# A change to a kernel

A Trainium2 kernel in raw Bass. Each change is traced through the code before it is run; then its result is given, and at the end why.

## The inputs

From the reference program:

~~~python
D_MODEL = 1024
BATCH = 1
SEQ = 256
DEPTH = 2
D_MIX = D_MODEL
D_ATTN = D_MIX // 2
D_CONV = D_MIX - D_ATTN
N_HEADS = 4
QK_NOPE = 128
QK_ROPE = 64
V_HEAD = D_ATTN // N_HEADS
Q_LORA = 256
KV_LORA = 128
CONV_WIDTH = 3
D_IN = Q_LORA + KV_LORA + QK_ROPE + 3 * D_CONV
ROPE_BASE = 10000.0
Q_BLOCK = 128
D_FF = 2816
N_EXPERTS = 8
TOP_K = 2
D_FF_EXPERT = 3584
N_DENSE = (DEPTH + 1) // 2
N_MOE = DEPTH // 2
RMS_EPS = 1e-6
LN_EPS = 1e-5
DEEPNORM_ALPHA = (2 * DEPTH) ** 0.25
DEEPNORM_BETA = (8 * DEPTH) ** -0.25
ADA_INIT_SCALE = 0.1
kernel_name = "hybrid_mla_shortconv_moe_deepnorm_adaln"
_drawn_inputs = setup_inputs
def setup_inputs(seed: int = 0) -> dict:
    key = jax.random.key(seed)
    ks = iter(jax.random.split(key, 32))
    nrm = lambda shape, std: jax.random.normal(next(ks), shape, jnp.float32) * std
    gain = lambda shape: 1.0 + nrm(shape, 0.01)
    L = DEPTH
    x = nrm((BATCH, SEQ, D_MODEL), 1.0)
    c = nrm((BATCH, D_MODEL), 1.0)
    positions = (jnp.arange(SEQ, dtype=jnp.int32)[None, :]
                 + jax.random.randint(next(ks), (BATCH, 1), 0, 1024, dtype=jnp.int32))
    b_ada = nrm((L, 6, D_MODEL), 0.01)
    b_ada = b_ada.at[:, 2].add(1.0).at[:, 5].add(1.0).reshape(L, 6 * D_MODEL)
    return {
        "x": x,
        "c": c,
        "positions": positions,
        "w_in": nrm((L, D_MODEL, D_IN), D_MODEL ** -0.5),
        "q_norm_g": gain((L, Q_LORA)),
        "kv_norm_g": gain((L, KV_LORA)),
        "w_uq": nrm((L, Q_LORA, N_HEADS * (QK_NOPE + QK_ROPE)), Q_LORA ** -0.5),
        "w_ukv": nrm((L, KV_LORA, N_HEADS * (QK_NOPE + V_HEAD)), KV_LORA ** -0.5),
        "conv_w": nrm((L, CONV_WIDTH, D_CONV), CONV_WIDTH ** -0.5),
        "mix_norm_g": gain((L, D_MIX)),
        "w_o": nrm((L, D_MIX, D_MODEL), D_MIX ** -0.5 * DEEPNORM_BETA),
        "w_ada": nrm((L, D_MODEL, 6 * D_MODEL), D_MODEL ** -0.5 * ADA_INIT_SCALE),
        "b_ada": b_ada,
        "ln1_g": gain((L, D_MODEL)),
        "ln1_b": nrm((L, D_MODEL), 0.01),
        "ln2_g": gain((L, D_MODEL)),
        "ln2_b": nrm((L, D_MODEL), 0.01),
        "ffn_w_gate": nrm((N_DENSE, D_MODEL, D_FF), D_MODEL ** -0.5),
        "ffn_w_up": nrm((N_DENSE, D_MODEL, D_FF), D_MODEL ** -0.5),
        "ffn_w_down": nrm((N_DENSE, D_FF, D_MODEL), D_FF ** -0.5 * DEEPNORM_BETA),
        "moe_router_w": nrm((N_MOE, D_MODEL, N_EXPERTS), D_MODEL ** -0.5),
        "moe_router_b": nrm((N_MOE, N_EXPERTS), 0.01),
        "moe_w_gate": nrm((N_MOE, N_EXPERTS, D_MODEL, D_FF_EXPERT), D_MODEL ** -0.5),
        "moe_w_up": nrm((N_MOE, N_EXPERTS, D_MODEL, D_FF_EXPERT), D_MODEL ** -0.5),
        "moe_w_down": nrm((N_MOE, N_EXPERTS, D_FF_EXPERT, D_MODEL), D_FF_EXPERT ** -0.5 * DEEPNORM_BETA),
    }
def setup_inputs(seed=0):
    import zlib
    import numpy as np
    out = dict(_drawn_inputs(seed))
    spreads = {}
    factors = {'q_norm_g': 6.894,
     'kv_norm_g': 8.0,
     'mix_norm_g': 8.0,
     'ln1_g': 2.713,
     'ln2_g': 3.415,
     'moe_router_b': 31.567,
     'ln2_b': 2.863}
    for name, (base, spread) in spreads.items():
        noise = np.random.default_rng([zlib.crc32(name.encode()), seed]).standard_normal(out[name].shape)
        drawn = base * np.exp(spread * noise) if base else spread * noise
        out[name] = __import__('jax').numpy.asarray(drawn.astype(out[name].dtype))
    for name, factor in factors.items():
        out[name] = (out[name] * factor).astype(out[name].dtype)
    return out
~~~

## The kernel

This version passes the check below. Parts that the changes do not touch are left out, as marked.

~~~python
from contextlib import ExitStack
import numpy as np
import concourse.bass as bass
from concourse import mybir
F32 = mybir.dt.float32
F32R = mybir.dt.float32r
I32 = mybir.dt.int32
ALU = mybir.AluOpType
ACT = mybir.ActivationFunctionType
AX_X = mybir.AxisListType.X
P = 128
D = 1024
KC = D // P
T = 256
TT = T // P
# ... lines 16 to 22 left out
FF = 2816
FF_STEPS = FF // 256
E = 8
FE = 3584
E_STEPS = FE // 512
# ... lines 28 to 37 left out
UNIT = 1024
SRING = 4
# ... lines 40 to 46 stand in the diff
         ("ln1_g", KC), ("ln1_b", KC), ("ln2_g", KC), ("ln2_b", KC))
PRM_AT = {name: L * sum(rows for _, rows in SMALL[:n]) for n, (name, _) in enumerate(SMALL)}
PRM = L * sum(rows for _, rows in SMALL)
PRM_LOADS = len(SMALL)
# ... lines 51 to 56 stand in the diff
BANK7 += [("ssq_conv", 1), ("ada", 1, 5, 0), ("ada", 1, 5, 1), ("ssq_attn", 1)]
ADA_ORDER = [("ada", l, n) for l in range(L) for n in range(2 * VECS)]
FF_ADA = [("ada", 0, 10), ("ada", 0, 11)] + [("ada", 1, n) for n in range(FF_STEPS - 2)]
EARLY = 4
MIX_ADA = (((5, 6), (7, 8), (9,)), ((), (9, 10), (11,)))
def split2pi():
# ... lines 63 to 66 left out
        parts.append(part)
        rest -= part
# ... lines 69 to 75 stand in the diff
    with ExitStack() as ctx:
        def sb(name, shape, dt=F32, stack=ctx):
            return stack.enter_context(nc.sbuf_tensor(name, shape, dt))
        sems = {}
        def sem(name):
            sems[name] = ctx.enter_context(nc.semaphore(name))
            return sems[name]
        ps = ctx.enter_context(nc.psum_tensor("ps", [P, 8, 512], F32))
# ... lines 84 to 87 left out
        x_sb = sb("x_sb", [P, TT, D])
        yv = sb("yv", [P, TT, D])
        h_t = sb("h_t", [P, KC, T])
# ... lines 91 to 93 left out
        gate2 = sb("gate2", [P, D])
# ... lines 95 to 98 left out
        ident = sb("ident", [P, P])
        ones = sb("ones", [P, P])
        causal = sb("causal", [P, P])
        before = sb("before", [P, P])
# ... lines 103 to 106 left out
        c_act = sb("c_act", [P, KC])
# ... lines 108 to 173 left out
        h_hi = sb("h_hi", [P, KC, T], F32R, ff)
        h_lo = sb("h_lo", [P, KC, T], F32R, ff)
# ... lines 176 to 180 left out
        sel_t = h_lo[:, 0:2, P:T]
        y_hi = (h_hi[:, 0:4, P:T], h_hi[:, 4:8, P:T])
        y_lo = (hid_hi, hid_lo)
        ff.close()
        moe_acc, x_res, x_out = x_sb, ada_acc, x_sb
# ... lines 186 to 191 left out
        unit_hi, unit_lo, unit_used = sem("unit_hi"), sem("unit_lo"), sem("unit_used")
# ... lines 193 to 195 left out
        dve_order, act_order = sem("dve_order"), sem("act_order")
        bank7_full, bank7_free = sem("bank7_full"), sem("bank7_free")
        c_ready, angles, trig_ready = sem("c_ready"), sem("angles"), sem("trig_ready")
        xn_ready, fold_ready = sem("xn_ready"), sem("fold_ready")
        x_ready, xt_mm, ht_ready = sem("x_ready"), sem("xt_mm"), sem("ht_ready")
        ht2_ready, h_hi_ready, h_lo_ready = sem("ht2_ready"), sem("h_hi_ready"), sem("h_lo_ready")
# ... lines 202 to 215 left out
        attn_mm, attn_sq, attn_scaled, ya_mm = sem("attn_mm"), sem("attn_sq"), sem("attn_scaled"), sem("ya_mm")
# ... lines 217 to 222 left out
        sel_ready, selt_mm, selt_ready = sem("sel_ready"), sem("selt_mm"), sem("selt_ready")
        xg_mm, xg_ready, xg_hi_ready, xg_lo_ready = (sem("xg_mm"), sem("xg_ready"), sem("xg_hi_ready"),
# ... lines 225 to 231 stand in the diff
        def strip_src(l, n):
            vec, kh = n // 2, n % 2
            return a["w_ada"][l][kh * 512:(kh + 1) * 512, vec * D:(vec + 1) * D].rearrange("(c p) n -> p c n", p=P)
        def win_src(l, lo, hi):
            return a["w_in"][l][:, lo:hi].rearrange("(c p) n -> p c n", p=P)
# ... lines 237 to 247 left out
        for l in range(L):
# ... lines 249 to 265 left out
            if l == 0:
                for s in range(FF_STEPS + 1):
                    if s < FF_STEPS:
                        cols = slice(s * 256, (s + 1) * 256)
# ... lines 270 to 276 stand in the diff
                        rows = slice((s - 1) * 256, s * 256)
                        end = ff_first_unit(s) + 6 if s < FF_STEPS else FF_UNITS
                        loads.append((("dn", s - 1), [
                            (0, 2048, 2, a["ffn_w_down"][0][rows, :].rearrange("(c p) n -> p c n", p=P))],
# ... lines 281 to 283 left out
        for n, (name, parts, _) in enumerate(loads):
# ... lines 285 to 288 left out
        def slot_of(name):
            return raw[place_of[name]][:, :]
        def low_of(name):
            return low[place_of[name]][:, :]
        def wait_load(eng, name):
            eng.wait_ge(slot_full[place_of[name]], full_at[name])
# ... lines 295 to 301 left out
        for j in range(E_STEPS + 1):
            if j < E_STEPS:
                e_loads += [("g", j), ("u", j)]
# ... lines 305 to 310 stand in the diff
                return ht_ready, HT[v] + c + 1
            if c in ACT_C:
                return ht_ready, HT[v] + (8 if v else 4 * t) + ACT_C.index(c) + 1
            return ht2_ready, HT2[v] + (0 if v else 4 * t) + DVE_C.index(c) + 1
        def side(h, b):
            return h[:, 4 * b:4 * b + 4, P:T]
# ... lines 317 to 323 left out
        def _(sp):
            sp.dma_start(c_col[:, :], a["c"].rearrange("a (k p) -> p (a k)", p=P),
                         allow_slow_non_contiguous=True).then_inc(c_loaded, 16)
            for n, (name, parts, _) in enumerate(loads):
                if n >= RING:
                    s, value = loads[n - RING][2]
                    sp.wait_ge(s, value)
# ... lines 331 to 337 stand in the diff
                for m, (kind, j) in enumerate(e_loads):
# ... lines 339 to 341 left out
                    else:
                        sp.wait_ge(unit_used, i * E_UNITS + (FF_UNITS + 4 * (m - RING + 1)))
# ... lines 344 to 364 left out
            for t in range(TT):
                for half in range(2):
                    cols = slice(half * 512, (half + 1) * 512)
# ... lines 368 to 371 left out
        def _(pool):
# ... lines 373 to 387 left out
            pool.affine_select(out=causal[:, :], in_=causal[:, :], compare_op=ALU.is_ge, fill=MASKED,
# ... lines 389 to 394 stand in the diff
            def link(ins):
                count[0] += 1
                ins.then_inc(act_order, 1)
                act.wait_ge(act_order, count[0])
            def ada_init(k):
                if k >= 2:
                    act.wait_ge(bank7_full, bank7(("ada", (k - 2) // VECS, (k - 2) % VECS,
                                                   1 if (k - 2) % VECS in GATES else 0)) + 1)
                act.activation(ada_acc[:, k % 2, :], ada_bias[:, :], ACT.Copy, scale=ident[:, k:k + 1]).then_inc(ada_set, 1)
            def drain_ada(l, vec, part=0):
# ... lines 405 to 417 left out
            def modulate(v, l, row, last, t):
                if v == 0:
                    act.wait_ge(bank7_free, bank7(last) + 1)
                    shift, scale = modc[:, l, row, :], modc[:, l, row + 1, :]
                else:
                    act.wait_ge(fold_ready, v)
                    shift, scale = modf[:, v, 0, :], modf[:, v, 1, :]
# ... lines 425 to 438 stand in the diff
            def ln_rows(k):
                if k >= 1:
                    act.wait_ge(x_ready, TT * k)
                for dst, src in ((ln_g, a[f"ln{k % 2 + 1}_g"]), (ln_b, a[f"ln{k % 2 + 1}_b"])):
                    act.dma_start(dst[:, :], src[k // 2:k // 2 + 1, :].to_broadcast([P, D])).then_inc(ln_loaded, 16)
            act.wait_ge(bias_zero, 1)
            act.dma_start(ada_bias[0:L * VECS, :], a["b_ada"].rearrange("l (v n) -> (l v) n", n=D)).then_inc(bias_loaded, 16)
# ... lines 446 to 463 left out
            def mixer(l):
# ... lines 465 to 533 left out
                act.activation(p_t0[:, :, 0:P], ps[:, 0, :].rearrange("p (h q) -> p h q", h=HEADS), ACT.Copy).then_inc(pt_ready, 1)
                act.wait_ge(pt_mm, 3 * l + 3)
                act.activation(p_t1[:, :, :], ps[:, 3, :].rearrange("p (h q) -> p h q", h=HEADS), ACT.Copy).then_inc(pt_ready, 1)
# ... lines 537 to 542 left out
                act.activation(gstd[:, 1, :], ps[:, 7, 0:TT], ACT.Sqrt, scale=1.0 / 512,
# ... lines 544 to 551 stand in the diff
                act.wait_ge(hid_done, s + 1)
                if s >= 1:
                    act.wait_ge(unit_used, ff_first_unit(s + 1))
                act.activation(hid_hi[:, :].rearrange("p (f n) -> p f n", f=4), hid, ACT.Copy).then_inc(hid_hi_ready, 1)
            def ff_unit(name, lo, u):
                if lo == 0:
                    wait_load(act, name)
                if u >= SRING:
                    act.wait_ge(unit_used, u - SRING + 1)
                act.activation(w_hi[:, u % SRING, :], slot_of(name)[:, lo:lo + UNIT], ACT.Copy).then_inc(unit_hi, 1)
            def drain_ff_ada(i):
                l, n = FF_ADA[i][1:]
# ... lines 564 to 580 stand in the diff
                    if s >= 1:
# ... lines 582 to 609 left out
            def gathered(i):
# ... lines 611 to 614 left out
                e.then_inc(xg_ready, 1)
                act.wait_ge(xg_ready, i + 1)
                act.activation(xg_hi[:, 0:KC // 2, :], xg[:, 0:KC // 2, :], ACT.Copy).then_inc(xg_hi_ready, 1)
            gathered(0)
# ... lines 619 to 625 stand in the diff
                if not head:
                    gathered(i)
                for k in range(HEAD if head else 0, E_UNITS):
                    moe_hi(i, k)
                    for what, j in after.get(k, ()):
                        if what == "silu":
                            act.wait_ge(unit_used, i * E_UNITS + (FF_UNITS + moe_first_unit(j) + 4))
                            act.wait_ge(hid_done, i * E_STEPS + (FF_STEPS + j))
                            act.activation(sil[:, :], ps[:, GATE_BANKS[j % 2], :], ACT.Silu).then_inc(silu_done, 1)
                        elif what == "rows":
                            ln_rows(j)
                        else:
                            act.wait_ge(hidt_mm, i * E_STEPS + (j + 1))
                            act.activation(hid_hi[:, :], ps[:, 2, :], ACT.Copy).then_inc(hid_hi_ready, 1)
                if tail:
                    gathered(i + 1)
                    moe_hi(i + 1, 0)
                    moe_hi(i + 1, 1)
                act.wait_ge(unit_used, i * E_UNITS + (FF_UNITS + E_UNITS))
                for half in range(2):
                    act.activation(y_hi[half], ps[:, 3 + half, :].rearrange("p (f n) -> p f n", f=4), ACT.Copy).then_inc(y_ready, 1)
                if tail:
                    moe_hi(i + 1, 2)
                    moe_hi(i + 1, 3)
# ... lines 650 to 663 left out
        def _(dve):
            count = [0]
            def link(ins):
                count[0] += 1
                ins.then_inc(dve_order, 1)
                dve.wait_ge(dve_order, count[0])
            def ada_part(l, n, first, last):
                k, name, kh = ADA_ORDER.index(("ada", l, n)), ("ada", l, n), n % 2
                w = slot_of(name).rearrange("p (c n) -> p c n", c=4)
                acc = ada_acc[:, (k // 2) % 2, :]
                for c in range(first, last):
                    if c == 0:
# ... lines 676 to 679 left out
                        if kh == 0:
                            dve.wait_ge(ada_set, k // 2 + 1)
                        else:
# ... lines 683 to 692 stand in the diff
            def ada(l, n):
                ada_part(l, n, 0, 4)
            def modulate(v, l, row, last, t):
                if v == 0:
                    dve.wait_ge(bank7_free, bank7(last) + 1)
                    shift, scale = modc[:, l, row, :], modc[:, l, row + 1, :]
                else:
                    shift, scale = modf[:, v, 0, :], modf[:, v, 1, :]
# ... lines 701 to 720 stand in the diff
                scale = modc[:, l, row + 1, :]
                dve.tensor_tensor(modf[:, v, 1, :], prm_col((v - 1) // 2, name + "_g", 0, KC), scale, ALU.mult)
                link(dve.tensor_tensor(modf[:, v, 0, :], prm_col((v - 1) // 2, name + "_b", 0, KC), scale, ALU.mult))
                dve.tensor_tensor(modf[:, v, 0, :], modf[:, v, 0, :], modc[:, l, row, :], ALU.add).then_inc(fold_ready, 1)
                dve.wait_ge(fold_ready, v)
            def layer_norm(k, t, gated):
                for half in range(2):
                    cols = slice(half * 512, (half + 1) * 512)
# ... lines 729 to 743 left out
            def residual(k, t):
                dst = x_res[:, t, :] if k == 2 else x_sb[:, t, :]
                dve.wait_ge(xn_ready, TT * k + t + 1)
                dve.wait_ge(ln_loaded, 32 * (k + 1))
                if k == 2:
                    link(dve.scalar_tensor_tensor(dst, yv[:, t, :], ALPHA, ln_g[:, :], ALU.mult, ALU.mult))
                    dve.scalar_tensor_tensor(dst, ln_b[:, :], ALPHA, dst, ALU.mult, ALU.add).then_inc(x_ready, 1)
                else:
                    link(dve.tensor_tensor(dst, yv[:, t, :], ln_g[:, :], ALU.mult))
                    dve.tensor_tensor(dst, dst, ln_b[:, :], ALU.add).then_inc(x_ready, 1)
# ... lines 754 to 770 left out
            def rotate(dst1, dst2, x1, x2, cos, sin, tmp):
                dve.tensor_tensor(tmp[0], x1, cos, ALU.mult)
                dve.tensor_tensor(tmp[1], x2, sin, ALU.mult)
                dve.tensor_tensor(tmp[2], x2, cos, ALU.mult)
# ... lines 775 to 781 stand in the diff
                    angle_table()
# ... lines 783 to 866 left out
                if l >= 1:
                    dve.wait_ge(x_ready, TT * 2 * l)
                dve.wait_ge(bank7_free, bank7(("ada", l, 2, 1)) + 1)
# ... lines 870 to 872 left out
                dve.wait_ge(bank7_free, bank7(("ssq_attn", l)) + 1)
                link(dve.reciprocal(grr[:, 1, :], gstd[:, 1, :]))
                def gated(t, half, cols):
                    dve.wait_ge(ya_mm, 2 * TT * l + 2 * t + half + 1)
                    link(dve.scalar_tensor_tensor(att_tmp[:, cols], ps[:, (0, 5)[t] + half, :], grr[:, 1, t:t + 1],
# ... lines 878 to 894 stand in the diff
                                  w_hi[:, u % SRING, :].bitcast(F32), ALU.subtract).then_inc(unit_lo, 1)
# ... lines 896 to 899 left out
            def hidden_lo(n, value):
                dve.wait_ge(hid_hi_ready, n + 1)
                dve.tensor_tensor(hid_lo[:, :].rearrange("p (f n) -> p f n", f=4), value,
# ... lines 903 to 914 stand in the diff
                        ada_part(*FF_ADA[s][1:], k, k + 1)
# ... lines 916 to 936 left out
            dve.wait_ge(x_ready, TT)
# ... lines 938 to 942 left out
            def moe_lo(i, k):
                m = k // 4
                q = (FF_UNITS + k) % SRING
                dve.wait_ge(unit_hi, i * E_UNITS + (FF_UNITS + k + 1))
# ... lines 947 to 958 stand in the diff
                ins = dve.max(top[:, t, :], logit[:, t, :])
            link(ins)
            for t in range(TT):
                dve.tensor_scalar(expo[:, t, :], logit[:, t, :], top[:, t, 0:1], None, ALU.subtract).then_inc(rel_ready, 1) \
# ... lines 963 to 1017 left out
            def gathered(i):
# ... lines 1019 to 1023 left out
                ins.then_inc(xg2_ready, 1)
                dve.wait_ge(xg2_ready, i + 1)
# ... lines 1026 to 1029 left out
                half = slice(0, KC // 2)
                dve.tensor_tensor(xg_lo[:, half, :], xg[:, half, :], xg_hi[:, half, :].bitcast(F32),
                                  ALU.subtract).then_inc(xg_lo_ready, 1)
            gathered(0)
# ... lines 1034 to 1042 stand in the diff
                if not head:
                    gathered(i)
                for k in range(HEAD if head else 0, E_UNITS):
                    moe_lo(i, k)
                    for what, j in after.get(k, ()):
# ... lines 1048 to 1060 stand in the diff
                        dve.wait_ge(selt_mm, i + 1)
                        dve.tensor_copy(sel_t, ps[:, 5, 0:T].rearrange("p (t n) -> p t n", t=TT)).then_inc(selt_ready, 1)
                        build_sel(i + 1)
                if tail:
# ... lines 1065 to 1070 stand in the diff
                                      ps[:, 3 + half, :].rearrange("p (f n) -> p f n", f=4), y_hi[half].bitcast(F32),
                                      ALU.subtract).then_inc(y_lo_ready, 1)
                if tail:
                    moe_lo(i + 1, 2)
                for half in range(2):
                    for t in range(TT):
                        dve.wait_ge(scatter_mm, i * 4 + (2 * half + t + 1))
                        dve.wait_ge(acc_ready, i * 4 + 1)
                        if not tail and not head:
                            dve.wait_ge(res_added, (i - E + 1) * 4)
                        cols = slice(half * 512, (half + 1) * 512)
                        acc = moe_acc[:, t, cols]
                        if tail:
                            dve.scalar_tensor_tensor(acc, ps[:, SCATTER_BANKS[t][half], :], share[:, t, bass.ds(i, 1)], acc,
                                                     ALU.mult, ALU.add).then_inc(acc_ready, 1)
                        else:
                            dve.scalar_tensor_tensor(acc, ps[:, SCATTER_BANKS[t][half], :], share[:, t, bass.ds(i, 1)],
                                                     gate2[:, cols], ALU.mult, ALU.mult).then_inc(acc_ready, 1)
                            dve.wait_ge(acc_ready, i * 4 + (2 * half + t + 2))
# ... lines 1090 to 1096 stand in the diff
            dve.wait_ge(bank7_free, len(BANK7))
            item(E - 1, True, False)
# ... lines 1099 to 1112 left out
            for t in range(TT):
# ... lines 1114 to 1119 left out
                for half in range(2):
                    cols = slice(half * 512, (half + 1) * 512)
                    dve.scalar_tensor_tensor(x_out[:, t, cols], yv[:, t, cols], rstd[:, t:t + 1], ln_b[:, cols],
                                             ALU.mult, ALU.add).then_inc(x_ready, 1)
        @block.tensor
        def _(pe):
            def use_bank7(use):
                k = bank7(use)
                if k >= 1:
                    pe.wait_ge(bank7_free, k)
            def ada(l, vec, part=0):
                k = l * VECS + vec
                use_bank7(("ada", l, vec, part))
# ... lines 1133 to 1145 stand in the diff
                                      start=False, stop=True, skip_group_check=True)
                    m.then_inc(bank7_full, 1)
                    return
                pe.wait_ge(ada_summed, 2 * (k + 1))
                if vec in GATES:
                    m = pe.matmul(ps[:, 7, :], ones[:, :], acc[:, part * 512:(part + 1) * 512], start=True, stop=True)
                else:
                    for c in range(KC):
                        m = pe.matmul(ps[:, 7, c:c + 1], acc[:, c * P:(c + 1) * P], ones[:, 0:1], start=True, stop=True)
                m.then_inc(bank7_full, 1)
            def warm(n, bank, l):
                pe.wait_ge(bank7_free, bank7(("ada", l, 2, 0)) + 1)
                for _ in range(n):
                    pe.matmul(ps[:, bank, :], ident[:, :], gate1[:, 0:512], start=True, stop=True)
            def turn_input(v, t):
                x = yv if v >= 1 else x_sb
                if v >= 1:
                    pe.wait_ge(xn_ready, TT * (v - 1) + t + 1)
                else:
# ... lines 1165 to 1182 stand in the diff
                    turn_input(2, 0)
                wait_load(pe, ("wa", l))
                wa = slot_of(("wa", l))[:, 0:KC * ZA].rearrange("p (c n) -> p c n", c=KC)
                order = ((0, 4, 1, 5, 2, 6, 3, 7), range(KC))[l]
                for t in range(TT):
                    for n, c in enumerate(order):
                        if l == 1 and t == 0 and n == 6:
                            turn_input(2, 1)
                        pe.wait_ge(*chunk_ready(2 * l, t, c))
# ... lines 1192 to 1298 left out
                for h in range(HEADS):
                    bank, o = 2 + 2 * (h // 2), (h % 2) * T
# ... lines 1301 to 1321 left out
            def three(o, x_hi, x_lo, hi, lo, first, last):
                pe.matmul(o, x_lo, hi, start=first, stop=False, skip_group_check=True)
# ... lines 1324 to 1345 stand in the diff
                def part(f, t, half):
                    u = (FF_UNITS - 2 if last else ff_first_unit(s + 1) + 4) + f
                    pe.wait_ge(unit_lo, u + 1)
                    x = slice(f * T + t * P, f * T + (t + 1) * P)
                    cols = slice(half * 512, (half + 1) * 512)
# ... lines 1351 to 1362 left out
                else:
                    for f in range(2):
# ... lines 1365 to 1367 left out
                        m.then_inc(unit_used, 1)
            def ff_ada(i, part):
                l, n = FF_ADA[i][1:]
                if n % 2 and (part == 0 or n // 2 in GATES):
# ... lines 1372 to 1388 stand in the diff
                        pe.wait_ge(hid_done, s)
                    ff_rows(s, 1, 1)
# ... lines 1391 to 1394 left out
            mixer(1)
            pe.wait_ge(rt_loaded, 32)
# ... lines 1397 to 1402 stand in the diff
                    pe.matmul(o, h_t[:, c, t * P:(t + 1) * P], router_w[:, c, :], start=(c == 0), stop=False)
                m = pe.matmul(o, ones[0:1, :], router_b[:, :], start=False, stop=True)
            m.then_inc(logit_mm, 1)
            warm(2, 3, 1)
# ... lines 1407 to 1418 left out
                m.then_inc(xg_mm, 1)
# ... lines 1420 to 1426 stand in the diff
                    at = (k % 4) * UNIT
                    return w_hi[:, (FF_UNITS + k) % SRING, :], low[moe_slot(k // 4)][:, at:at + UNIT]
                def rows(j, what, bank):
                    for k in range(4):
                        hi, lo = unit(moe_first_unit(j) + 4 * what + k)
                        for c in range(2):
                            cols = slice(c * 512, (c + 1) * 512)
                            cc = 2 * k + c
# ... lines 1435 to 1440 stand in the diff
                    for f in range(4):
                        m = pe.transpose(ps[:, 2, f * P:(f + 1) * P], hid[:, f, :], ident[:, :])
                    m.then_inc(hidt_mm, 1)
                def down(j):
                    pe.wait_ge(hid_lo_ready, steps + (FF_STEPS + j + 1))
                    for f in range(4):
                        hi, lo = unit((moe_first_unit(j + 1) + 8 if j < E_STEPS - 1 else E_UNITS - 4) + f)
                        for half in range(2):
                            cols = slice(half * 512, (half + 1) * 512)
# ... lines 1450 to 1472 left out
                pe.wait_ge(selt_ready, i + 1)
# ... lines 1474 to 1500 stand in the diff
_INS = ['x', 'c', 'positions', 'w_in', 'q_norm_g', 'kv_norm_g', 'w_uq', 'w_ukv', 'conv_w', 'mix_norm_g', 'w_o',
# ... lines 1502 to 1518 left out
~~~

## The check

Each version is built for the chip and then run in the instruction-level simulator with its race detector on. The run must end, and the outputs must be finite and agree with the reference within bounds. A version can fail by a data race, a semaphore race, a deadlock, NaN or inf, wrong values, a read of memory that it has not written, or a refusal by the build. The simulator fills memory that was never written with NaN and refuses most reads of bytes that still belong to an earlier tile.

## Change 1, to the kernel above

~~~diff
--- before.py
+++ after.py
@@ -40,7 +40,7 @@
 HEAD = 4
 SCATTER_BANKS = ((5, 6), (7, 2))
 GATE_BANKS = (0, 7)
-FF_UNITS = 6 * FF_STEPS
+FF_UNITS = 6 * (FF_STEPS - 1) + 2
 E_UNITS = 12 * E_STEPS
 E_LOADS = 3 * E_STEPS
 SMALL = (("q_norm_g", Q_LORA // P), ("kv_norm_g", KV_LORA // P), ("mix_norm_g", KC), ("conv_w", 3 * CC),
@@ -51,6 +51,7 @@
 VECS = 6
 GATES = (2, 5)
 BANK7 = [("ada", 0, 0, 0), "params", ("ada", 0, 1, 0)]
+PE_ROWS = (1, 2, 3)
 BANK7 += [("ada", 0, 2, 0), ("ada", 0, 2, 1), ("ada", 0, 3, 0), ("ssq_conv", 0), ("ada", 0, 4, 0), ("ssq_attn", 0)]
 BANK7 += [("ada", 0, 5, 0), ("ada", 0, 5, 1), ("ada", 1, 0, 0), ("ada", 1, 1, 0)]
 BANK7 += [("ada", 1, 2, 0), ("ada", 1, 2, 1), ("ada", 1, 3, 0), ("ada", 1, 4, 0)]
@@ -69,7 +70,7 @@
     parts.append(float(np.float32(rest)))
     return parts
 def ff_first_unit(s):
-    return 0 if s == 0 else 4 + 6 * (s - 1)
+    return 6 * (s - 1)
 def moe_first_unit(j):
     return 0 if j == 0 else 8 + 12 * (j - 1)
 def trunk(nc, a, out):
@@ -225,7 +226,7 @@
                                                      sem("xg_lo_ready"))
         y_ready, y_lo_ready, scatter_mm, acc_ready = (sem("y_ready"), sem("y_lo_ready"), sem("scatter_mm"),
                                                       sem("acc_ready"))
-        ff_mm = sem("ff_mm")
+        ff_mm, ff0_mm = sem("ff_mm"), sem("ff0_mm")
         res_added, z_ready = sem("res_added"), sem("z_ready")
         xg2_ready, xg2_hi = sem("xg2_ready"), sem("xg2_hi")
         out_done = sem("out_done")
@@ -270,7 +271,7 @@
                         loads.append((("gu", s), [
                             (0, 2048, KC, a["ffn_w_gate"][0][:, cols].rearrange("(c p) n -> p c n", p=P)),
                             (2048, 4096, KC, a["ffn_w_up"][0][:, cols].rearrange("(c p) n -> p c n", p=P))],
-                            (unit_used, ff_first_unit(s) + 4)))
+                            (unit_used, ff_first_unit(s) + 4) if s else (ff0_mm, 1)))
                     if s < FF_STEPS:
                         load_ada(*FF_ADA[s][1:])
                     if s >= 1:
@@ -305,6 +306,7 @@
             if j >= 1:
                 e_loads.append(("d", j - 1))
         HT, HT2 = (0, 8, 20, 32), (0, 8, 12, 16)
+        XT_BANK = ((0, 2), (2, 5), (0, 2), (0, 2))
         ACT_C, DVE_C = (0, 1, 2, 3), (4, 5, 6, 7)
         def chunk_ready(v, t, c):
             if v >= 1 and t == 0:
@@ -331,7 +333,7 @@
                 for lo, hi, chunks, src in parts:
                     dst = raw[n % RING][:, lo:hi].rearrange("p (c n) -> p c n", c=chunks)
                     sp.dma_start(dst, src).then_inc(half_full[n] if n < EARLY and lo == 0 else slot_full[n % RING], 16)
-                if name == ("ada", 0, 1):
+                if name == ("ada", 0, 3):
                     for t in range(TT):
                         sp.dma_start(x_sb[:, t, :], a["x"][0, t * P:(t + 1) * P, :]).then_inc(x_loaded, 16)
             def expert_loads(i, e, first):
@@ -389,6 +391,8 @@
                                base=0, pattern=[[-1, P]], channel_multiplier=1)
             pool.affine_select(out=before[:, :], in_=before[:, :], compare_op=ALU.is_gt, fill=0.0,
                                base=0, pattern=[[1, P]], channel_multiplier=-1).then_inc(consts, 1)
+            pool.wait_ge(xn_ready, 3 * TT)
+            pool.memset(moe_acc[:, :, :], 0.0).then_inc(acc_ready, 1)
         @block.scalar
         def _(act):
             count = [0]
@@ -425,14 +429,8 @@
                 tok = slice(t * P, (t + 1) * P)
                 for c in range(KC) if v >= 1 and t == 0 else ACT_C:
                     act.wait_ge(xt_mm, TT * KC * v + KC * t + (c | 3) + 1)
-                    act.activation(h_t[:, c, tok], ps[:, 2 * t + c // 4, (c % 4) * P:(c % 4 + 1) * P], ACT.Identity,
+                    act.activation(h_t[:, c, tok], ps[:, XT_BANK[v][t] + c // 4, (c % 4) * P:(c % 4 + 1) * P], ACT.Identity,
                                    scale=scale[:, c:c + 1], bias=shift[:, c:c + 1]).then_inc(ht_ready, 1)
-                if v == 1:
-                    act.wait_ge(ht_ready, HT[v] + (8 if t == 0 else 12))
-                    if t == 0:
-                        act.activation(h_hi[:, :, tok], h_t[:, :, tok], ACT.Copy).then_inc(h_hi_ready, 1)
-                    else:
-                        act.activation(side(h_hi, 0), side(h_t, 0), ACT.Copy).then_inc(h_hi_ready, 1)
             def layer_std(k, t):
                 act.wait_ge(var_ready, TT * k + t + 1)
                 act.activation(std[:, t:t + 1], meanvar[:, t, 1:2], ACT.Sqrt, bias=eps[:, 1:2]).then_inc(std_ready, 1)
@@ -544,8 +542,10 @@
                                bias=eps[:, 0:1]).then_inc(bank7_free, 1)
             mixer(0)
             def ff_silu(s):
-                act.wait_ge(unit_used, ff_first_unit(s) + 4)
-                if s >= 1:
+                if s == 0:
+                    act.wait_ge(ff0_mm, 1)
+                else:
+                    act.wait_ge(unit_used, ff_first_unit(s) + 4)
                     act.wait_ge(hid_done, s)
                 act.activation(sil[:, :], ps[:, 0, :], ACT.Silu).then_inc(silu_done, 1)
             def ff_hid(s):
@@ -564,17 +564,21 @@
                 if n % 2:
                     for part in range(2 if n // 2 in GATES else 1):
                         drain_ada(l, n // 2, part)
-            for k in range(4):
-                ff_unit(("gu", 0), k * UNIT, k)
             layer_std(0, 0)
             modulate(1, 0, 2, None, 0)
             layer_std(0, 1)
             modulate(1, 0, 2, None, 1)
+            act.wait_ge(ht_ready, HT[1] + 12)
+            act.activation(h_hi[:, 0:4, :], h_t[:, 0:4, :], ACT.Copy).then_inc(h_hi_ready, 1)
+            act.wait_ge(ht2_ready, HT2[1] + 4)
+            act.activation(h_hi[:, 4:8, :], h_t[:, 4:8, :], ACT.Copy).then_inc(h_hi_ready, 1)
+            for k in range(4):
+                ff_unit(("gu", 1), k * UNIT, k)
             for s in range(FF_STEPS + 1):
                 u = ff_first_unit(s)
                 if s < FF_STEPS:
                     for k in range(4):
-                        if s >= 1:
+                        if s >= 2:
                             ff_unit(("gu", s), k * UNIT, u + k)
                         if s >= 1 and k == 2:
                             ff_hid(s - 1)
@@ -619,7 +623,7 @@
             def item(i, head, tail):
                 after = {}
                 if head and not tail:
-                    after[60] = [("rows", 3)]
+                    after[20] = [("rows", 3)]
                 for j in range(E_STEPS):
                     after.setdefault(moe_first_unit(j) + 6, []).insert(0, ("silu", j))
                     after.setdefault(moe_first_unit(j + 1) + 6 if j < E_STEPS - 1 else E_UNITS - 2, []).append(("hidt", j))
@@ -683,10 +687,10 @@
                             dve.wait_ge(ada_summed, k)
                     if c == 2 and k < EARLY:
                         wait_load(dve, name)
-                    if c == 3 and k < EARLY:
+                    if c == 3 and k in PE_ROWS:
                         continue
                     ins = dve.scalar_tensor_tensor(acc, w[:, c, :], c_act[:, 4 * kh + c:4 * kh + c + 1], acc, ALU.mult, ALU.add)
-                    if c < (2 if k < EARLY else 3):
+                    if c < (2 if k in PE_ROWS else 3):
                         link(ins)
                     else:
                         ins.then_inc(ada_summed, 1)
@@ -701,20 +705,8 @@
                 tok = slice(t * P, (t + 1) * P)
                 for c in DVE_C:
                     dve.wait_ge(xt_mm, TT * KC * v + KC * t + (c | 3) + 1)
-                    dve.tensor_scalar(h_t[:, c, tok], ps[:, 2 * t + c // 4, (c % 4) * P:(c % 4 + 1) * P],
+                    dve.tensor_scalar(h_t[:, c, tok], ps[:, XT_BANK[v][t] + c // 4, (c % 4) * P:(c % 4 + 1) * P],
                                       scale[:, c:c + 1], shift[:, c:c + 1], ALU.mult, ALU.add).then_inc(ht2_ready, 1)
-                if v == 1:
-                    dve.wait_ge(ht2_ready, HT2[v] + 4)
-                    link(dve.tensor_copy(side(h_hi, 1), side(h_t, 1)))
-                    for b in (1, 0):
-                        if b == 0:
-                            dve.wait_ge(h_hi_ready, 2)
-                        dve.tensor_tensor(side(h_lo, b), side(h_t, b), side(h_hi, b).bitcast(F32),
-                                          ALU.subtract).then_inc(h_lo_ready, 1)
-            def first_lo():
-                dve.wait_ge(h_hi_ready, 1)
-                dve.tensor_tensor(h_lo[:, :, 0:P], h_t[:, :, 0:P], h_hi[:, :, 0:P].bitcast(F32),
-                                  ALU.subtract).then_inc(h_lo_ready, 1)
             def fold(v):
                 l, row, name = v // 2, 2 * (v % 2), ("ln1", "ln2")[(v - 1) % 2]
                 dve.wait_ge(bank7_free, bank7(("ada", l, (1, 4)[v % 2], 0)) + 1)
@@ -775,7 +767,7 @@
                 link(dve.tensor_tensor(tmp[3], x1, sin, ALU.mult))
                 dve.tensor_tensor(dst1, tmp[0], tmp[1], ALU.subtract)
                 return dve.tensor_tensor(dst2, tmp[2], tmp[3], ALU.add)
-            def mixer(l, between, behind):
+            def mixer(l, behind):
                 if l == 0:
                     modulate(0, 0, 0, ("ada", 0, 1, 0), 0)
                     modulate(0, 0, 0, ("ada", 0, 1, 0), 1)
@@ -878,17 +870,13 @@
                                                   gate1[:, cols], ALU.mult, ALU.mult))
                     link(dve.tensor_tensor(yv[:, t, cols], yv[:, t, cols], att_tmp[:, cols], ALU.add))
                 fold(2 * l + 1)
-                between(0)
-                between(1)
+                behind(0)
                 layer_norm(2 * l, 0, gated)
                 normalise(2 * l, 0)
-                between(2)
-                between(3)
+                behind(1)
                 layer_norm(2 * l, 1, gated)
-                if l == 0:
-                    first_lo()
                 normalise(2 * l, 1)
-                behind()
+                modulate(2 * l + 1, l, 2, None, 1)
             def ff_unit(name, lo, u):
                 dve.wait_ge(unit_hi, u + 1)
                 dve.tensor_tensor(low_of(name)[:, lo:lo + UNIT], slot_of(name)[:, lo:lo + UNIT],
@@ -903,12 +891,19 @@
                                   hid_hi[:, :].bitcast(F32).rearrange("p (f n) -> p f n", f=4),
                                   ALU.subtract).then_inc(hid_lo_ready, 1)
             dve.wait_ge(x_loaded, 16 * TT)
-            mixer(0, lambda k: ff_unit(("gu", 0), k * UNIT, k), lambda: modulate(1, 0, 2, None, 1))
+            mixer(0, lambda t: None)
+            for half in range(2):
+                c0 = slice(4 * half, 4 * half + 4)
+                dve.wait_ge(h_hi_ready, half + 1)
+                dve.tensor_tensor(h_lo[:, c0, :], h_t[:, c0, :], h_hi[:, c0, :].bitcast(F32),
+                                  ALU.subtract).then_inc(h_lo_ready, 1)
+            for k in range(4):
+                ff_unit(("gu", 1), k * UNIT, k)
             for s in range(FF_STEPS + 1):
                 u = ff_first_unit(s)
                 if s < FF_STEPS:
                     for k in range(4):
-                        if s >= 1:
+                        if s >= 2:
                             ff_unit(("gu", s), k * UNIT, u + k)
                         if s >= 1 and k == 2:
                             hidden_lo(s - 1, hid)
@@ -947,12 +942,17 @@
                 part = slice((k % 4) * UNIT, (k % 4 + 1) * UNIT)
                 dve.tensor_tensor(low[moe_slot(m)][:, part], raw[moe_slot(m)][:, part],
                                   w_hi[:, q, :].bitcast(F32), ALU.subtract).then_inc(unit_lo, 1)
-            mixer(1, lambda k: moe_lo(0, k), lambda: modulate(3, 1, 2, None, 1))
+            def head_lo(t):
+                moe_lo(0, 2 * t)
+                moe_lo(0, 2 * t + 1)
+            mixer(1, head_lo)
             for ap in (pads[:], cnt[:]):
                 dve.memset(ap, 0.0)
             dve.memset(place[:, :, ITEMS:], -1.0)
             dve.memset(share[:, :, ITEMS:], 0.0)
             dve.tensor_copy(e_no[:, :], slot_no[:, 0:E])
+            dve.wait_ge(bank7_free, len(BANK7))
+            residual(2, 0)
             dve.wait_ge(logit_mm, 1)
             link(dve.tensor_copy(logit[:, :, :], ps[:, 4, 0:TT * E].rearrange("p (t e) -> p t e", t=TT)))
             for t in range(TT):
@@ -1034,9 +1034,6 @@
             dve.wait_ge(plan_ready, 1)
             def item(i, head, tail):
                 after = {}
-                if head and not tail:
-                    after[28], after[32] = [("residual", 0)], [("residual", 1)]
-                    after[40], after[44] = [("fold", 0)], [("fold", 1)]
                 for j in range(E_STEPS):
                     after.setdefault(moe_first_unit(j) + 9, []).append(("hid", j))
                     after.setdefault(moe_first_unit(j + 1) + 6 if j < E_STEPS - 1 else E_UNITS - 2, []).append(("hidt", j))
@@ -1048,13 +1045,6 @@
                         if what == "hid":
                             dve.wait_ge(unit_used, i * E_UNITS + (FF_UNITS + moe_first_unit(j) + 8))
                             hidden(i * E_STEPS + (FF_STEPS + j))
-                        elif what == "residual":
-                            dve.wait_ge(bank7_free, len(BANK7))
-                            residual(2, j)
-                        elif what == "fold":
-                            dve.wait_ge(x_ready, TT * 2 + j + 1)
-                            link(dve.tensor_tensor(moe_acc[:, j, :], moe_acc[:, j, :], gate2[:, :], ALU.mult))
-                            link(dve.tensor_tensor(x_res[:, j, :], x_res[:, j, :], moe_acc[:, j, :], ALU.add))
                         else:
                             hidden_lo(i * E_STEPS + (FF_STEPS + j), ps[:, 2, :].rearrange("p (f n) -> p f n", f=4))
                     if k == 16:
@@ -1065,6 +1055,10 @@
                     gathered(i + 1)
                     moe_lo(i + 1, 0)
                     moe_lo(i + 1, 1)
+                elif head:
+                    for t in range(TT):
+                        link(dve.tensor_tensor(moe_acc[:, t, :], moe_acc[:, t, :], gate2[:, :], ALU.mult))
+                        link(dve.tensor_tensor(x_res[:, t, :], x_res[:, t, :], moe_acc[:, t, :], ALU.add))
                 for half in range(2):
                     dve.wait_ge(y_ready, i * 2 + (half + 1))
                     dve.tensor_tensor(y_lo[half][:, :].rearrange("p (f n) -> p f n", f=4),
@@ -1090,7 +1084,7 @@
                             dve.tensor_tensor(x_res[:, t, cols], x_res[:, t, cols], acc, ALU.add).then_inc(res_added, 1)
                     if tail and half == 0:
                         moe_lo(i + 1, 3)
-            dve.memset(moe_acc[:, :, :], 0.0).then_inc(acc_ready, 1)
+            residual(2, 1)
             with dve.Fori(0, E - 1) as i:
                 item(i, True, True)
             n_items = dve.value_load(plan_i[0:1, 0:1], min_val=E, max_val=ITEMS)
@@ -1133,13 +1127,13 @@
                 acc = ada_acc[:, k % 2, :]
                 if 2 * k < EARLY:
                     pe.wait_ge(c_ready, 1)
-                    for kh in range(2):
-                        name = ("ada", l, 2 * vec + kh)
-                        wait_load(pe, name)
-                        w = slot_of(name)[:, 3 * D:4 * D]
+                    rows = [n for n in (2 * vec, 2 * vec + 1) if n in PE_ROWS]
+                    for n in rows:
+                        wait_load(pe, ("ada", l, n))
+                        w = slot_of(("ada", l, n))[:, 3 * D:4 * D]
                         for c in range(KC):
-                            pe.matmul(ps[:, 7, c:c + 1], w[:, c * P:(c + 1) * P], c_act[:, 4 * kh + 3:4 * kh + 4],
-                                      start=(kh == 0 and c == 0), stop=False, skip_group_check=True)
+                            pe.matmul(ps[:, 7, c:c + 1], w[:, c * P:(c + 1) * P], c_act[:, 4 * (n % 2) + 3:4 * (n % 2) + 4],
+                                      start=(n == rows[0] and c == 0), stop=False, skip_group_check=True)
                     pe.wait_ge(ada_summed, 2 * (k + 1))
                     for c in range(KC):
                         m = pe.matmul(ps[:, 7, c:c + 1], acc[:, c * P:(c + 1) * P], ones[:, 0:1],
@@ -1165,18 +1159,22 @@
                     pe.wait_ge(x_loaded, 16 * TT)
                 for c in range(KC):
                     o = (c % 4) * P
-                    pe.transpose(ps[:, 2 * t + c // 4, o:o + P], x[:, t, c * P:(c + 1) * P], ident[:, :]).then_inc(xt_mm, 1)
+                    pe.transpose(ps[:, XT_BANK[v][t] + c // 4, o:o + P], x[:, t, c * P:(c + 1) * P], ident[:, :]).then_inc(xt_mm, 1)
             pe.wait_ge(consts, 1)
             pe.wait_ge(ident_ready, 1)
+            wait_load(pe, ("ada", 0, 0))
+            for _ in range(5):
+                pe.matmul(ps[:, 4, :], ident[:, :], slot_of(("ada", 0, 0))[:, 0:512], start=True, stop=True)
             ada(0, 0)
             use_bank7("params")
             pe.wait_ge(prm_loaded, 16 * PRM_LOADS)
             pe.transpose(ps[:, 7, 0:PRM], prm_rows[:, :], ident[0:PRM, 0:PRM]).then_inc(bank7_full, 1)
+            wait_load(pe, ("ada", 0, 2))
+            for _ in range(3):
+                pe.matmul(ps[:, 4, :], ident[:, :], slot_of(("ada", 0, 2))[:, 0:512], start=True, stop=True)
+            ada(0, 1)
             turn_input(0, 0)
             turn_input(0, 1)
-            for _ in range(4):
-                pe.matmul(ps[:, 4, :], ident[:, :], x_sb[:, 0, 0:512], start=True, stop=True)
-            ada(0, 1)
             def mixer(l):
                 if l >= 1:
                     warm(2, 2, 1)
@@ -1324,22 +1322,28 @@
                 pe.matmul(o, x_hi, lo, start=False, stop=False, skip_group_check=True)
                 return pe.matmul(o, x_hi, hi, start=False, stop=last, skip_group_check=True)
             mixer(0)
-            def ff_rows(s, what, bank, toks=((0, T),), release=True):
+            def ff_first(t, what):
+                w = slot_of(("gu", 0))[:, what * 2048:(what + 1) * 2048].rearrange("p (c n) -> p c n", c=KC)
+                for f in range(2):
+                    for c in range(KC):
+                        pe.wait_ge(*chunk_ready(1, t, c))
+                        m = pe.matmul(ps[:, what, f * T + t * P:f * T + (t + 1) * P], w[:, c, f * P:(f + 1) * P],
+                                      h_t[:, c, t * P:(t + 1) * P], start=(c == 0), stop=(c == KC - 1))
+                return m
+            def ff_rows(s, what, bank):
                 for k in range(2):
                     u = ff_first_unit(s) + 2 * what + k
                     pe.wait_ge(unit_lo, u + 1)
                     hi = w_hi[:, u % SRING, :].rearrange("p (c n) -> p c n", c=4)
                     at = (2 * what + k) * UNIT
                     lo = low_of(("gu", s))[:, at:at + UNIT].rearrange("p (c n) -> p c n", c=4)
-                    for b, e in toks:
-                        for f in range(2):
-                            for c in range(4):
-                                cc, cols = 4 * k + c, slice(f * P, (f + 1) * P)
-                                m = three(ps[:, bank, f * T + b:f * T + e], hi[:, c, cols], lo[:, c, cols],
-                                          h_hi[:, cc, b:e], h_lo[:, cc, b:e], b == 0 and k == 0 and f == 0 and c == 0,
-                                          e == T and k == 1 and f == 1 and c == 3)
-                    if release:
-                        m.then_inc(unit_used, 1)
+                    for f in range(2):
+                        for c in range(4):
+                            cc, cols = 4 * k + c, slice(f * P, (f + 1) * P)
+                            m = three(ps[:, bank, f * T:(f + 1) * T], hi[:, c, cols], lo[:, c, cols],
+                                      h_hi[:, cc, :], h_lo[:, cc, :], k == 0 and f == 0 and c == 0,
+                                      k == 1 and f == 1 and c == 3)
+                    m.then_inc(unit_used, 1)
             def ff_down(s):
                 pe.wait_ge(hid_lo_ready, s + 1)
                 last = s == FF_STEPS - 1
@@ -1372,17 +1376,18 @@
                     ada(l, n // 2, part)
             for s in range(FF_STEPS + 1):
                 if s == 0:
-                    pe.wait_ge(h_lo_ready, 1)
-                    ff_rows(0, 0, 0, ((0, P),), False)
+                    wait_load(pe, ("gu", 0))
+                    ff_first(0, 0)
+                    ff_first(0, 1)
                     turn_input(1, 1)
-                    ff_rows(0, 1, 1, ((0, P),), False)
-                    pe.wait_ge(h_lo_ready, 3)
-                    ff_rows(0, 0, 0, ((P, T),))
-                    ff_rows(0, 1, 1, ((P, T),))
+                    ff_first(1, 0)
+                    ff_first(1, 1).then_inc(ff0_mm, 1)
                 elif s < FF_STEPS:
                     if s >= 1:
                         ff_ada(s - 1, 0)
                         pe.wait_ge(silu_done, s)
+                    if s == 1:
+                        pe.wait_ge(h_lo_ready, 2)
                     ff_rows(s, 0, 0)
                     if s >= 1:
                         ff_ada(s - 1, 1)
@@ -1397,6 +1402,7 @@
             for t in range(TT):
                 o = ps[:, 4, t * E:(t + 1) * E]
                 if t == 1:
+                    warm(3, 0, 1)
                     turn_input(3, 1)
                 for c in range(KC):
                     pe.wait_ge(*chunk_ready(3, t, c))
@@ -1420,7 +1426,18 @@
             pe.wait_ge(bank7_free, len(BANK7))
             gather(0)
             warm(3, 3, 1)
-            def item(i, head, tail):
+            def scatter(i):
+                for half in range(2):
+                    pe.wait_ge(y_ready, i * 2 + (half + 1))
+                    for t in range(TT):
+                        pe.matmul(ps[:, SCATTER_BANKS[t][half], :], sel_t[:, t, :], y_hi[half],
+                                  start=True, stop=False, skip_group_check=True)
+                for half in range(2):
+                    pe.wait_ge(y_lo_ready, i * 2 + (half + 1))
+                    for t in range(TT):
+                        pe.matmul(ps[:, SCATTER_BANKS[t][half], :], sel_t[:, t, :], y_lo[half][:, :],
+                                  start=False, stop=True, skip_group_check=True).then_inc(scatter_mm, 1)
+            def item(i, head, tail, prior):
                 units, steps = i * E_UNITS, i * E_STEPS
                 def unit(k):
                     pe.wait_ge(unit_lo, units + (FF_UNITS + k + 1))
@@ -1435,6 +1452,8 @@
                             m = three(ps[:, bank, :], xg_hi[:, cc, :], xg_lo[:, cc, :], hi[:, cols], lo[:, cols],
                                       cc == 0, cc == KC - 1)
                         m.then_inc(unit_used, 1)
+                        if prior and j == 0 and what == 0 and k == 0:
+                            scatter(i - 1)
                 def turn(j):
                     pe.wait_ge(hid_done, steps + (FF_STEPS + j + 1))
                     pe.wait_ge(hid_lo_ready, steps + (FF_STEPS + j))
@@ -1474,27 +1493,17 @@
                 if tail:
                     gather(i + 1)
                 down(E_STEPS - 1)
-                if tail:
-                    pe.wait_ge(xg_ready, i + 2)
-                    pe.wait_ge(xg2_ready, i + 2)
-                for half in range(2):
-                    pe.wait_ge(y_ready, i * 2 + (half + 1))
-                    for t in range(TT):
-                        pe.matmul(ps[:, SCATTER_BANKS[t][half], :], sel_t[:, t, :], y_hi[half],
-                                  start=True, stop=False, skip_group_check=True)
-                for half in range(2):
-                    pe.wait_ge(y_lo_ready, i * 2 + (half + 1))
-                    for t in range(TT):
-                        pe.matmul(ps[:, SCATTER_BANKS[t][half], :], sel_t[:, t, :], y_lo[half][:, :],
-                                  start=False, stop=True, skip_group_check=True).then_inc(scatter_mm, 1)
-            with pe.Fori(0, E - 1) as i:
-                item(i, True, True)
+            item(0, True, True, False)
+            with pe.Fori(1, E - 1) as i:
+                item(i, True, True, True)
             pe.wait_ge(plan_ready, 1)
             n_items = pe.value_load(plan_i[0:1, 0:1], min_val=E, max_val=ITEMS)
-            item(E - 1, True, False)
+            item(E - 1, True, False, True)
+            scatter(E - 1)
             def overflow(r):
                 with pe.If(n_items > E + r):
-                    item(E + r, False, False)
+                    item(E + r, False, False, False)
+                    scatter(E + r)
                     if r + 1 < OVER:
                         overflow(r + 1)
             overflow(0)
~~~

### Trace

1. Hunks in order.
- `FF_UNITS` 66 to 62; `PE_ROWS = (1, 2, 3)` added; `ff_first_unit(s)` becomes `6 * (s - 1)`.
- New semaphore `ff0_mm`, which releases the load ("gu", 0). `XT_BANK` gives the transpose banks; v=1 uses 2,3 and 5,6.
- The x loads move behind ("ada", 0, 3). Pool zeroes `moe_acc` after `xn_ready` 6.
- ACT and DVE: `h_hi`/`h_lo` made in two halves; ("gu", 1) units made before the loop; `ff_silu(0)` waits on `ff0_mm`; `ln_rows(3)` moves to k=20.
- DVE: `ada_part` uses `PE_ROWS`; `between` dropped; `residual(2, t)` moved early; the fold moved to the item's tail.
- PE: `ada` rows by `PE_ROWS`; new filler matmuls into bank 4 from ada slots; fp32 `ff_first`; `warm(3, 0, 1)`; `scatter` moved into the next item.

2. Unit numbering. gu1 has units 0-3, dn0 4-5, gu2 6-9, dn1 10-11. At the end, gu10 has 54-57 and dn9 58-59; dn10 has 60-61. Total 40 + 22 = 62 = `FF_UNITS`. `ff_down(0)` takes `ff_first_unit(1) + 4` = 4, and the last takes 60. `ff_hid(1)` waits for `unit_used` 6, which follows dn0's units 4-5. The ring holds: unit 4 waits for `unit_used` 1. For experts, 62 % 4 = 2 and 84 % 4 = 0, so ring slots repeat per item. This closes. The DVE lines that call `hidden(s)` in the dense loop are left out, so a possible negative wait there is not judged.

3. Does `ff_first` accumulate correctly? For t=0, f=0 writes columns 0-127 over eight c; f=1 then starts at 256-383 and clears the bits of a closed group. For t=1 the columns are 128-255 and 384-511. By the Trainium skill's PSUM page, a start clears bits and not data, and no group is open across a start. Operands are `slot_of(("gu", 0))` and `h_t`, both plain fp32. `wait_load(pe, ("gu", 0))` and `chunk_ready(1, t, c)` precede the reads. Banks 0 and 1 were read by `gated` for t=0, before `xn_ready` 1, which the transposes of v=1 wait for. Closed.

4. Transposes of v=1, t=1 write banks 5 and 6. `gated` reads `(0, 5)[t] + half`, so 5 and 6 for t=1, and `xn_ready` 2 follows it. Closed. The t=0 transposes go to banks 2 and 3; bank 2's last attention readers are left out.

5. `h_hi`: ACT waits `HT[1] + 12` = 20, which is 8 + 8 + 4, and `ht2_ready` 12 = 8 + 4. DVE waits for `h_hi_ready` 1 and 2, then posts `h_lo_ready` 1 and 2; PE waits for 2 at s=1. Closed. Releasing ("gu", 0) on the last `ff_first` matmul covers all its PE reads, since matmuls complete in program order.

6. `ada_part`. n=0 now runs c = 0..3 on DVE: `link` for c<3, `ada_summed` at c=3. For n=1,2,3, DVE stops after c=2 and PE supplies chunk 3. `ada(0, 0)` has rows [1], `ada(0, 1)` has rows [2, 3]; the first matmul starts the bank and the others overwrite or add. Arithmetic closes.

7. The new filler reads. PE runs:
`wait_load(pe, ("ada", 0, 0))`
`pe.matmul(ps[:, 4, :], ident[:, :], slot_of(("ada", 0, 0))[:, 0:512], start=True, stop=True)`.
Who writes columns 0:512, and which semaphore reports it? SP issues each part with `.then_inc(half_full[n] if n < EARLY and lo == 0 else slot_full[n % RING], 16)`. For n=0, EARLY=4, the part with lo == 0 posts to `half_full[0]`; only the later part posts to `slot_full[0]`. `wait_load` is `eng.wait_ge(slot_full[place_of[name]], full_at[name])`. So PE waits for the upper part only and then reads the lower part.

8. Could another wait cover it? Before this, PE waits for `consts` and `ident_ready`, neither of them posted by the load. DVE separates the two arrivals: `if c == 2 and k < EARLY: wait_load(dve, name)`, so chunks 0 and 1 are not what `slot_full` stands for. The old PE read was `[:, 3 * D:4 * D]`, in the upper part, so its `wait_load` was enough. Could issue order on SP help? The Trainium skill's DMA page says completion is not FIFO per issuing engine, and that two DMAs through one engine are not ordered; only the full completion count says the data landed. The lower part's count is never awaited by PE before the read.

9. The second filler reads `slot_of(("ada", 0, 2))[:, 0:512]` after `wait_load(pe, ("ada", 0, 2))`. Between the two fillers PE waits for `c_ready`, the load of ("ada", 0, 1), `ada_summed` 2 (n=0 and n=1 only), `prm_loaded` and bank 7 uses. None of them is posted after n=2's lower part. It has the same gap. The product in bank 4 is discarded, so values are unaffected; the fault is an unordered DMA write and PE read of SBUF.

10. Moved scatter. PE's item i+1 waits for `unit_lo` of its unit 0, which DVE makes after `gathered(i + 1)`, and ACT's unit likewise follows its own `gathered`; this replaces the removed `xg_ready` and `xg2_ready` waits. `y_ready` for i needs from PE only work inside item i, `gather(i + 1)` included, and `y_lo_ready` follows it, so there is no cycle. ACT makes unit 3 without PE's scatter; unit 4 needs unit 0, released before the scatter. Bank 7, scattered for t=1 half 0, is read before `moe_lo(i + 1, 3)`; banks 6 and 2 are read before `moe_lo(i + 1, 4)`. `sel_t` is rewritten at k=16, after DVE has waited for all four `scatter_mm` of the earlier item. Closed.

11. Pool's memset. `xn_ready` 6 follows `normalise(2, 1)`, when x_sb's layer-norm reads are finished; `residual(2, t)` writes `ada_acc`. DVE waits for `acc_ready` 1 in item 0. The tail fold precedes the last item's write to `moe_acc`. Closed. `residual(2, 0)` needs `ln_loaded` 96; ACT's call `ln_rows(2)` is left out, so its placement is not judged.

12. Weighing. The counts, the scatter move and the early memset hold on the printed lines. The filler matmuls read the half of the strip whose arrival is counted on another semaphore. It is also the first fault met, in PE's opening lines. Forecast: the race detector reports the PE read of ("ada", 0, 0)'s lower half against its load. The remaining doubt is whether the detector treats loads issued from one queue as ordered.

Verdict before the run: it fails with a data race (chance of passing: 27 in 100).

### Result

The version passed the check. It also gave the right result on a Trainium2 chip.

## Why change 1 passed

A near version failed with a data race:

~~~text
PsumBankConflict: PSUM bank conflict (core 0): PE WRITE(ps) and the earlier DVE READ(ps) both use PSUM bank 5, partitions 0-31, and nothing orders them: the earlier instruction is DVE instruction #426 and engine PE is only synchronized with DVE instructions through #423.
[cut]
~~~

From that version to this one:

~~~diff
--- before.py
+++ after.py
@@ -1403,5 +1403,5 @@
                 o = ps[:, 4, t * E:(t + 1) * E]
                 if t == 1:
-                    warm(3, 5, 1)
+                    warm(3, 0, 1)
                     turn_input(3, 1)
                 for c in range(KC):
~~~

The riskiest place is the added `warm(3, 0, 1)` before `turn_input(3, 1)` in the router loop. `warm` itself waits only on `bank7_free`, so the bank must already be free.

In the mixer with l=1, DVE's `gated` reads `ps[:, (0, 5)[t] + half, :]`: banks 0 and 1 for t=0, banks 5 and 6 for t=1. The t=0 transposes of v=3 wait for `xn_ready` 5, which `normalise(2, 0)` raises after the bank 0 reads. They fill banks 0 and 1 (`XT_BANK[3]` is (0, 2)), and ACT alone drains them. Before `t == 1`, PE has passed `pe.wait_ge(*chunk_ready(3, t, c))` for t=0, that is `ht_ready` 33 to 40. Every reader of bank 0 has therefore finished.

Bank 5 had no such cover. Its last l=1 reader before the filler is `gated` for t=1, which ends before `xn_ready` 6. PE waits for that value only inside `turn_input(3, 1)`, after the filler. The message reports a PE write against a DVE read of bank 5; DVE #426 is likely that `gated` read.

The deciding rule is in the PSUM page and the message: two engines on one bank and quadrant need an ordering.

The trace in hindsight. No step visited `warm(3, 0, 1)`; step 1 listed it and nothing tested it. The `XT_BANK` table, `gated`'s `(0, 5)[t]` and `chunk_ready` show why bank 0 is free there and bank 5 would not be.

Steps 7 to 9 and 12 forecast a race on `slot_of(("ada", 0, 0))[:, 0:512]`. The passing version still has this read, and no report came. Step 12 left open whether the checker orders loads from one queue, yet still forecast a data race. Likely it does; no printed message says so. If data were late, only bank 4 filler products would change, and step 9 already said they are discarded; the right chip result does not prove the order.

The counts recheck: 40 + 22 = 62 units, `HT[1] + 12` = 20, and the scatter and memset steps hold.

To carry over. When filler matmuls are added to a PSUM bank, list that bank's last readers on other engines and find a PE wait that covers them before the filler, not in the call that follows it.
